# A change to a kernel

A Trainium2 kernel in Tile. Each change is traced through the code before it is run; then its result is given, and at the end why.

## The inputs

From the reference program:

~~~python
D_MODEL = 2048
BATCH = 1
SEQ = 512
DEPTH = 1
N_HEADS = 8
HEAD_DIM = 64
V_DIM = 2 * HEAD_DIM
ATTN_WIDTH = N_HEADS * V_DIM
Q_BLOCK = 128
CONV_CH = 1024
CONV_K = 31
D_FF = 5632
FFN_CONV_K = 3
PLE_DIM = 256
EPS = 1e-6
LN_EPS = 1e-5
Q_COLS = N_HEADS * 2 * HEAD_DIM
K_COLS = N_HEADS * 2 * HEAD_DIM
V_COLS = N_HEADS * V_DIM
GLU_COLS = 2 * CONV_CH
GATE_COLS = 2 * D_MODEL
IN_COLS = Q_COLS + K_COLS + V_COLS + GLU_COLS + GATE_COLS
kernel_name = "hybrid_diffattn_conformer_convffn_block"
_first_inputs = setup_inputs
~~~

The reference program's inputs, by name, type and shape:

~~~text
x: float32 [1, 512, 2048]
p: float32 [1, 1, 512, 256]
g_mix: float32 [1, 2048]
w_in: float32 [1, 2048, 9216]
lam_q1: float32 [1, 64]
lam_k1: float32 [1, 64]
lam_q2: float32 [1, 64]
lam_k2: float32 [1, 64]
g_subln: float32 [1, 128]
w_attn_br: float32 [1, 1024, 2048]
conv_w: float32 [1, 31, 1024]
conv_b: float32 [1, 1024]
ln_g: float32 [1, 1024]
ln_b: float32 [1, 1024]
w_conv_br: float32 [1, 1024, 2048]
w_o: float32 [1, 2048, 2048]
g_ffn: float32 [1, 2048]
w_up: float32 [1, 2048, 11264]
ffn_conv_w: float32 [1, 3, 11264]
ffn_conv_b: float32 [1, 11264]
w_down: float32 [1, 5632, 2048]
g_ple: float32 [1, 2048]
w_ple_gate: float32 [1, 2048, 2048]
w_ple_proj: float32 [1, 256, 2048]
g_final: float32 [2048]
~~~

## The kernel

This version passes the check below.

~~~python
from contextlib import ExitStack
import numpy as np
import concourse.bacc as bacc
import concourse.bass as bass
import concourse.tile as tile
from concourse import mybir
from concourse.bass_utils import run_bass_kernel_spmd
from concourse.masks import make_identity
F32 = mybir.dt.float32
F32R = mybir.dt.float32r
AF = mybir.ActivationFunctionType
ALU = mybir.AluOpType
AX = mybir.AxisListType
P = 128
S = 512
D = 2048
KD = D // P
NH = 8
CC = 1024
KC = CC // P
CK = 31
DFF = 5632
KF = DFF // P
PLE = 256
EPS = 1e-6
LN_EPS = 1e-5
LAM_INIT = 0.8 - 0.6
PARTS = [8, 8, 10, 10, 8]
SLOTS = 80
C_GMIX, C_GFFN, C_GPLE, C_GFIN = 0, 16, 32, 48
C_CW = 64
C_CB = C_CW + KC * CK
C_LG = C_CB + KC
C_LB = C_LG + KC
C_FW = C_LB + KC
C_FB = C_FW + 2 * KF * 3
C_GS = C_FB + 2 * KF
C_LAM = C_GS + 1
NPAR = C_LAM + 256
class Group:
    def __init__(self, w, rhs, evict, tok=False, before=None):
        self.w, self.rhs, self.evict, self.tok, self.before = w, rhs, evict, tok, before
        self.n = w.shape[0]
class Kernel:
    def __init__(self, tc, ctx, t):
        self.tc, self.nc, self.t = tc, tc.nc, t
        pool = lambda name, bufs, **k: ctx.enter_context(tc.tile_pool(name=name, bufs=bufs, **k))
        self.const = pool("const", 1)
        self.slots = pool("slots", SLOTS)
        self.wraw = pool("wraw", 3)
        self.whi = pool("whi", 3)
        self.wlo = pool("wlo", 3)
        self.small = pool("small", 4)
        self.mm = pool("mm", 5, space=bass.MemoryType.PSUM)
        self.aux = pool("aux", 3, space=bass.MemoryType.PSUM)
        self.bg = []
    def A(self, dt=F32):
        return self.slots.tile([P, S], dt, tag="a", name="a")
    def X(self):
        return self.aux.tile([P, S], F32, tag="x", name="x")
    def sm(self, n=4, tag="s"):
        return self.small.tile([P, n], F32, tag=tag + str(n), name="sm")
    def add_bg(self, gen, rate=1):
        self.bg.append((gen, rate))
        return gen
    def pump(self):
        for item in list(self.bg):
            gen, rate = item
            for _ in range(rate):
                try:
                    next(gen)
                except StopIteration:
                    self.bg.remove(item)
                    break
    def drain(self, gen):
        for item in list(self.bg):
            if item[0] is gen:
                for _ in gen:
                    pass
                if item in self.bg:
                    self.bg.remove(item)
    def split(self, src, scale=None):
        nc = self.nc
        hi, lo = self.A(F32R), self.A(F32R)
        if scale is None:
            nc.scalar.activation(hi, src, AF.Copy)
            nc.vector.tensor_tensor(lo, src, hi.bitcast(F32), op=ALU.subtract)
        else:
            nc.scalar.activation(hi, src, AF.Copy, scale=scale)
            nc.vector.scalar_tensor_tensor(lo, src, scale, hi.bitcast(F32), op0=ALU.mult, op1=ALU.subtract)
        return hi, lo
    def colsum(self, acc):
        nc = self.nc
        ps = self.X()
        for j in range(4):
            nc.tensor.matmul(ps[:, j:j + 1], lhsT=acc[:, j * P:(j + 1) * P], rhs=self.ones[:, 0:1], start=True, stop=True)
        return ps[:, 0:4]
    def rsqrt(self, ss, scale, eps):
        nc = self.nc
        v, r, a, r2 = self.sm(), self.sm(), self.sm(), self.sm()
        nc.vector.tensor_scalar(v, ss, scale, eps, op0=ALU.mult, op1=ALU.add)
        nc.gpsimd.tensor_tensor(r, v, self.mhalf, op=ALU.pow)
        nc.vector.tensor_tensor(a, v, r, op=ALU.mult)
        nc.vector.tensor_tensor(a, a, r, op=ALU.mult)
        nc.vector.tensor_scalar(a, a, -0.5, 1.5, op0=ALU.mult, op1=ALU.add)
        nc.vector.tensor_tensor(r2, r, a, op=ALU.mult)
        return r2
    def bcast(self, r):
        nc = self.nc
        d, b, ps = self.A(), self.A(), self.X()
        for j in range(4):
            nc.vector.tensor_scalar(d[:, j * P:(j + 1) * P], self.ident, r[:, j:j + 1], None, op0=ALU.mult)
        nc.tensor.matmul(ps, lhsT=self.ones, rhs=d, start=True, stop=True)
        nc.scalar.activation(b, ps, AF.Copy)
        return b
    def square_add(self, src, acc):
        nc = self.nc
        if acc is None:
            acc = self.A()
            nc.scalar.activation(acc, src, AF.Square)
        else:
            q = self.A()
            nc.scalar.activation(q, src, AF.Square)
            nc.vector.tensor_tensor(acc, acc, q, op=ALU.add)
        return acc
    def run(self, groups):
        nc = self.nc
        chunks = [(g, c) for g in groups for c in range(g.n)]
        raws, preps = {}, {}
        def dma(i):
            if i < len(chunks):
                g, c = chunks[i]
                raw = self.wraw.tile([P, 2, S], F32, tag="w", name="wraw")
                nc.sync.dma_start(out=raw, in_=g.w[c])
                raws[i] = raw
        def prep(i):
            if i < len(chunks):
                raw = raws.pop(i)
                hi = self.whi.tile([P, 2, S], F32R, tag="w", name="whi")
                lo = self.wlo.tile([P, 2, S], F32R, tag="w", name="wlo")
                nc.scalar.activation(hi, raw, AF.Copy)
                nc.vector.tensor_tensor(lo, raw, hi.bitcast(F32), op=ALU.subtract)
                preps[i] = hi, lo
        LD, LP = 3, 1
        yield from self.start(dma, prep, LD, LP)
        for i, (g, c) in enumerate(chunks):
            if i > 0:
                dma(i + LD)
                prep(i + LP)
            if c == 0:
                if g.before:
                    g.before()
                g.ps = [self.mm.tile([P, S], F32, tag="m", name="m") for _ in range(4)]
            wh, wl = preps.pop(i)
            for kk in range(2):
                k = 2 * c + kk
                st, sp = k == 0, k == 2 * g.n - 1
                xh, xl = g.rhs(k)
                for m in range(4):
                    ms = slice(m * P, (m + 1) * P)
                    if g.tok:
                        a = ((xh[:, ms], wh[:, kk]), (xh[:, ms], wl[:, kk]), (xl[:, ms], wh[:, kk]))
                    else:
                        a = ((wh[:, kk, ms], xh), (wh[:, kk, ms], xl), (wl[:, kk, ms], xh))
                    for n, (l, r) in enumerate(a):
                        nc.tensor.matmul(g.ps[m], lhsT=l, rhs=r, start=st and n == 0, stop=sp and n == 2)
            if c == g.n - 1:
                g.evict(g.ps)
            self.pump()
            yield
    def start(self, dma, prep, LD, LP):
        nc, t = self.nc, self.t
        self.xs = []
        xacc = None
        self.par = self.const.tile([P, NPAR], F32, name="par")
        nc.sync.dma_start(out=self.par, in_=t["par"])
        nx = 0
        def loadx():
            nonlocal xacc, nx
            raw = self.wraw.tile([P, 2, S], F32, tag="w", name="xraw")
            nc.sync.dma_start(out=raw, in_=t["xT"][:, 2 * nx:2 * nx + 2, :])
            for kk in range(2):
                k = 2 * nx + kk
                self.xs.append(self.split(raw[:, kk], self.col(C_GMIX + k)))
                xacc = self.square_add(raw[:, kk], xacc)
            nx += 1
        loadx()
        dma(0)
        prep(0)
        self.ident = self.const.tile([P, P], F32, name="ident")
        make_identity(nc, self.ident)
        self.ones = self.const.tile([P, P], F32, name="ones")
        nc.gpsimd.memset(self.ones, 1.0)
        self.mhalf = self.const.tile([P, 4], F32, name="mhalf")
        nc.gpsimd.memset(self.mhalf, -0.5)
        loadx()
        dma(1)
        prep(1)
        for _ in range(KD // 2 - 2):
            loadx()
        for i in range(2, LD + 1):
            dma(i)
        self.xacc = xacc
        self.dist = self.const.tile([P, S], F32, name="dist")
        nc.gpsimd.iota(self.dist, pattern=[[-1, S]], base=384, channel_multiplier=1, allow_small_or_imprecise_dtypes=True)
        nc.gpsimd.affine_select(out=self.dist, in_=self.dist, pattern=[[-1, S]], compare_op=ALU.is_ge, fill=1e37, base=384, channel_multiplier=1)
        lp, ls = self.const.tile([P, 128], F32, name="lamp"), self.sm(2)
        for c in range(2):
            o = C_LAM + 128 * c
            nc.vector.tensor_tensor(lp[:, 64 * c:64 * c + 64], self.par[:, o:o + 64], self.par[:, o + 64:o + 128], op=ALU.mult)
        nc.vector.tensor_reduce(ls, lp.rearrange("p (a b) -> p a b", a=2), axis=AX.X, op=ALU.add)
        le = self.sm(2)
        nc.scalar.activation(le, ls, AF.Exp)
        self.nlam = self.const.tile([P, 1], F32, name="nlam")
        nc.vector.tensor_tensor(self.nlam, le[:, 1:2], le[:, 0:1], op=ALU.subtract)
        nc.vector.tensor_scalar(self.nlam, self.nlam, -LAM_INIT, None, op0=ALU.add)
        self.gsub = self.const.tile([P, 1], F32, name="gsub")
        nc.vector.tensor_scalar(self.gsub, self.col(C_GS), 1.0 - LAM_INIT, None, op0=ALU.mult)
        yield
    def col(self, c):
        return self.par[:, c:c + 1]
    def attention(self):
        nc = self.nc
        units = [(h, i) for h in range(NH) for i in range(4)]
        live = {}
        def scores(h, i):
            q, k = self.q[h], self.k[h]
            w = (i + 1) * P
            if i == 0:
                bias = self.A()
                nc.scalar.activation(bias, self.dist, AF.Copy, scale=-8.0 * 2.0 ** -(h + 1))
                live[h] = bias, self.sm(4, "ss"), self.A()
            bias = live[h][0]
            nm, sums, rc = self.sm(2, "nm"), self.sm(2, "su"), self.sm(2, "rc")
            es = []
            for c in range(2):
                s = self.X()
                cs = slice(64 * c, 64 * c + 64)
                nc.tensor.matmul(s[:, :w], lhsT=q[cs, i * P:(i + 1) * P], rhs=k[cs, :w], start=True, stop=True)
                e = self.A()
                nc.vector.tensor_tensor_reduce(out=e[:, :w], in0=s[:, :w], in1=bias[:, 384 - i * P:S], scale=-0.125, scalar=3.0e38,
                                               op0=ALU.add, op1=ALU.min, accum_out=nm[:, c:c + 1])
                nc.scalar.activation(e[:, :w], e[:, :w], AF.Exp, scale=-1.0, bias=nm[:, c:c + 1], accum_out=sums[:, c:c + 1])
                es.append(e)
            nc.vector.reciprocal(rc, sums)
            nc.vector.tensor_tensor(rc[:, 1:2], rc[:, 1:2], self.nlam, op=ALU.mult)
            nc.vector.tensor_scalar(es[0][:, :w], es[0][:, :w], rc[:, 0:1], None, op0=ALU.mult)
            nc.vector.scalar_tensor_tensor(es[0][:, :w], es[1][:, :w], rc[:, 1:2], es[0][:, :w], op0=ALU.mult, op1=ALU.add)
            live[h, i] = es[0]
        def transposes(h, i):
            a = live.pop((h, i))
            w = (i + 1) * P
            ps, at = self.X(), self.A()
            for b in range(i + 1):
                nc.tensor.transpose(out=ps[:, b * P:(b + 1) * P], in_=a[:, b * P:(b + 1) * P], identity=self.ident)
            nc.scalar.activation(at[:, :w], ps[:, :w], AF.Copy)
            live[h, i] = at
        def values(h, i):
            at = live.pop((h, i))
            ps = self.X()
            hv = slice((h % 4) * P, (h % 4 + 1) * P)
            for b in range(i + 1):
                nc.tensor.matmul(ps[:, :P], lhsT=at[:, b * P:(b + 1) * P], rhs=self.v[h // 4][b][:, hv], start=b == 0, stop=b == i)
            _, ss, o = live[h]
            oi = o[:, i * P:(i + 1) * P]
            nc.scalar.activation(oi, ps[:, :P], AF.Copy)
            sq = self.small.tile([P, P], F32, tag="sq", name="sq")
            nc.scalar.activation(sq, oi, AF.Square, accum_out=ss[:, i:i + 1])
        def finish(h):
            _, ss, o = live.pop(h)
            r = self.rsqrt(ss, 1.0 / P, EPS)
            for i in range(4):
                oi = o[:, i * P:(i + 1) * P]
                nc.vector.tensor_scalar(oi, oi, r[:, i:i + 1], None, op0=ALU.mult)
            yield
            ps, of = self.X(), self.A()
            for i in range(4):
                nc.tensor.transpose(out=ps[:, i * P:(i + 1) * P], in_=o[:, i * P:(i + 1) * P], identity=self.ident)
            nc.scalar.activation(of, ps, AF.Copy, scale=self.gsub)
            self.os[h] = self.split(of)
        fin = []
        n = step = 0
        pend = []
        while n < len(units) or pend or fin:
            for f in list(fin):
                try:
                    next(f)
                except StopIteration:
                    fin.remove(f)
            for p in list(pend):
                age = step - p[0]
                if age == 2:
                    transposes(*p[1])
                if age == 3:
                    values(*p[1])
                    pend.remove(p)
                    if p[1][1] == 3:
                        fin.append(finish(p[1][0]))
            if n < len(units) and units[n][0] in self.q:
                scores(*units[n])
                pend.append((step, units[n]))
                n += 1
            step += 1
            yield
    def conv(self):
        nc = self.nc
        ys = []
        for ct in range(KC):
            while ct not in self.us:
                yield
            u, y = self.us.pop(ct), self.A()
            w = C_CW + ct * CK
            nc.scalar.activation(y, u, AF.Identity, scale=self.col(w + CK - 1), bias=self.col(C_CB + ct))
            for k in range(CK - 2, -1, -1):
                s = CK - 1 - k
                nc.vector.scalar_tensor_tensor(y[:, s:], u[:, :S - s], self.col(w + k), y[:, s:], op0=ALU.mult, op1=ALU.add)
                yield
            ys.append(y)
        acc = self.A()
        nc.vector.tensor_tensor(acc, ys[0], ys[1], op=ALU.add)
        for y in ys[2:]:
            nc.vector.tensor_tensor(acc, acc, y, op=ALU.add)
            yield
        ss = self.colsum(acc)
        mu = self.sm()
        nc.vector.tensor_scalar(mu, ss, 1.0 / CC, None, op0=ALU.mult)
        mb = self.bcast(mu)
        yield
        acc = None
        for y in ys:
            nc.vector.tensor_tensor(y, y, mb, op=ALU.subtract)
            acc = self.square_add(y, acc)
            yield
        rb = self.bcast(self.rsqrt(self.colsum(acc), 1.0 / CC, LN_EPS))
        yield
        for ct, y in enumerate(ys):
            nc.vector.scalar_tensor_tensor(y, y, self.col(C_LG + ct), rb, op0=ALU.mult, op1=ALU.mult)
            sg = self.A()
            nc.scalar.activation(sg, y, AF.Sigmoid, bias=self.col(C_LB + ct))
            nc.vector.scalar_tensor_tensor(y, y, self.col(C_LB + ct), sg, op0=ALU.add, op1=ALU.mult)
            yield
            self.cs[ct] = self.split(y)
            yield
    def build(self):
        nc, t = self.nc, self.t
        wi = t["w_in"]
        groups = []
        self.q, self.k, self.v = {}, {}, {}
        self.os, self.us, self.cs = {}, {}, {}
        rhs_x = lambda k: self.xs[k]
        def stats1():
            self.r1 = self.rsqrt(self.colsum(self.xacc), 1.0 / D, EPS)
            self.rb1 = self.bcast(self.r1)
        def ev_v(half):
            def f(ps):
                if half == 0:
                    stats1()
                vs = []
                for tb in range(4):
                    v = self.A()
                    nc.vector.tensor_scalar(v, ps[tb], self.r1[:, tb:tb + 1], None, op0=ALU.mult)
                    vs.append(v)
                self.v[half] = vs
            return f
        def scaled(ps, rb):
            a = self.A()
            nc.vector.tensor_tensor(a, ps, rb, op=ALU.mult)
            return a
        def ev_qk(h0):
            def f(ps):
                z = [scaled(p, self.rb1) for p in ps]
                for j in range(2):
                    self.k[h0 + j] = z[2 + j]
                    self.q[h0 + j] = z[j]
            return f
        order = [("v", 0), ("qk", 0), ("qk", 2), ("v", 1), ("qk", 4), ("qk", 6)]
        for gi, (kind, a) in enumerate(order):
            if kind == "v":
                groups.append(Group(wi[gi], rhs_x, ev_v(a), tok=True))
            else:
                groups.append(Group(wi[gi], rhs_x, ev_qk(a)))
        def ev_glu(i):
            def f(ps):
                z = [scaled(p, self.rb1) for p in (ps[2], ps[3], ps[0], ps[1])]
                for j in range(2):
                    nc.scalar.activation(z[j], z[j], AF.Sigmoid)
                    nc.vector.tensor_tensor(z[2 + j], z[2 + j], z[j], op=ALU.mult)
                    self.us[2 * i + j] = z[2 + j]
            return f
        for i in range(4):
            groups.append(Group(wi[6 + i], rhs_x, ev_glu(i)))
        ga, gc = {}, {}
        def ev_gate(dst, mg):
            def f(ps):
                for m in range(4):
                    z = scaled(ps[m], self.rb1)
                    nc.scalar.activation(z, z, AF.Sigmoid)
                    dst[4 * mg + m] = z
            return f
        def ev_attn(mg):
            def f(ps):
                for m in range(4):
                    z = ga[4 * mg + m]
                    nc.vector.tensor_tensor(z, ps[m], z, op=ALU.mult)
            return f
        ms = {}
        def ev_conv(mg):
            def chain(zs):
                for m, z in zs:
                    nc.vector.tensor_tensor(z, z, ga.pop(m), op=ALU.add)
                    ms[m] = self.split(z)
                    yield
            def f(ps):
                zs = []
                for m in range(4):
                    z = gc.pop(4 * mg + m)
                    nc.vector.tensor_tensor(z, ps[m], z, op=ALU.mult)
                    zs.append((4 * mg + m, z))
                self.chain(chain(zs))
            return f
        self.chains = []
        for mg in range(4):
            groups.append(Group(wi[10 + mg], rhs_x, ev_gate(ga, mg)))
        for mg in range(4):
            groups.append(Group(t["w_attn"][mg], lambda k: self.os[k], ev_attn(mg),
                                before=(lambda: self.drain(self.g_attn)) if mg == 0 else None))
        for mg in range(4):
            groups.append(Group(wi[14 + mg], rhs_x, ev_gate(gc, mg)))
        def before_conv():
            self.drain(self.g_conv)
            self.xs = None
        for mg in range(4):
            groups.append(Group(t["w_conv"][mg], lambda k: self.cs[k], ev_conv(mg), before=before_conv if mg == 0 else None))
        self.x1, self.hs = {}, {}
        xr = {}
        def load_res(mg):
            def f():
                if mg == 0:
                    self.finish_chains()
                for m in range(4 * mg, 4 * mg + 4):
                    xr[m] = self.A()
                    nc.sync.dma_start(out=xr[m], in_=t["xT"][:, m, :])
            return f
        def ev_res(src, mg, dst, hs, gcol, last):
            def chain():
                for m in range(4 * mg, 4 * mg + 4):
                    self.nacc = self.square_add(dst[m], self.nacc)
                    hs[m] = self.split(dst[m], self.col(gcol + m))
                    yield
                if mg == 3:
                    last()
            def f(ps):
                for m in range(4):
                    z = src[4 * mg + m]
                    nc.vector.tensor_tensor(z, ps[m], z, op=ALU.add)
                    dst[4 * mg + m] = z
                self.chain(chain())
            return f
        self.nacc = None
        def stats(name):
            def f():
                setattr(self, name, self.bcast(self.rsqrt(self.colsum(self.nacc), 1.0 / D, EPS)))
                self.nacc = None
            return f
        for mg in range(4):
            groups.append(Group(t["w_o"][mg], lambda k: ms[k], ev_res(xr, mg, self.x1, self.hs, C_GFFN, stats("rb2")), before=load_res(mg)))
        hid = {}
        def ev_ffn(j0):
            def chain(us):
                for j in range(2):
                    ys = []
                    for u, ch in ((us[j], j0 + j), (us[2 + j], KF + j0 + j)):
                        y = self.A()
                        w = C_FW + 3 * ch
                        nc.scalar.activation(y, u, AF.Identity, scale=self.col(w + 2), bias=self.col(C_FB + ch))
                        for s in (1, 2):
                            nc.vector.scalar_tensor_tensor(y[:, s:], u[:, :S - s], self.col(w + 2 - s), y[:, s:], op0=ALU.mult, op1=ALU.add)
                        ys.append(y)
                        yield
                    yg, yv = ys
                    nc.scalar.activation(yg, yg, AF.Silu)
                    nc.vector.tensor_tensor(yg, yg, yv, op=ALU.mult)
                    hid[j0 + j] = self.split(yg)
                    yield
            def f(ps):
                self.finish_chains()
                self.chain(chain([scaled(p, self.rb2) for p in ps]))
            return f
        def ev_part(mg):
            def f(ps):
                for m in range(4):
                    z = self.x1[4 * mg + m]
                    nc.vector.tensor_tensor(z, ps[m], z, op=ALU.add)
            return f
        def forget():
            self.finish_chains()
            self.hs = None
        h2 = {}
        f0 = 0
        for pi, n in enumerate(PARTS):
            for j in range(f0, f0 + n, 2):
                groups.append(Group(t["w_up"][j // 2], lambda k: self.hs[k], ev_ffn(j)))
            last = pi == len(PARTS) - 1
            for mg in range(4):
                ev = ev_res(self.x1, mg, self.x1, h2, C_GPLE, stats("rb3")) if last else ev_part(mg)
                groups.append(Group(t["w_down"][mg][f0 // 2:(f0 + n) // 2], lambda k, f0=f0: hid[f0 + k], ev,
                                    before=(forget if last else self.finish_chains) if mg == 0 else None))
            f0 += n
        pj, ps_ = {}, []
        def load_p():
            raw = self.wraw.tile([P, 2, S], F32, tag="w", name="praw")
            nc.sync.dma_start(out=raw, in_=t["pT"])
            for k in range(2):
                ps_.append(self.split(raw[:, k]))
        def ev_proj(mg):
            def f(ps):
                for m in range(4):
                    z = self.A()
                    nc.vector.tensor_copy(z, ps[m])
                    pj[4 * mg + m] = z
            return f
        for mg in range(4):
            groups.append(Group(t["w_proj"][mg], lambda k: ps_[k], ev_proj(mg), before=load_p if mg == 0 else None))
        def ev_gate2(mg):
            def chain(zs):
                for m, z in zs:
                    nc.scalar.activation(z, z, AF.Sigmoid)
                    nc.vector.tensor_tensor(z, z, pj.pop(m), op=ALU.mult)
                    nc.vector.tensor_tensor(z, z, self.x1[m], op=ALU.add)
                    self.nacc = self.square_add(z, self.nacc)
                    self.x1[m] = z
                    yield
            def f(ps):
                self.chain(chain([(4 * mg + m, scaled(ps[m], self.rb3)) for m in range(4)]))
            return f
        for mg in range(4):
            groups.append(Group(t["w_gate"][mg], lambda k: h2[k], ev_gate2(mg), before=self.finish_chains if mg == 0 else None))
        self.g_attn = self.add_bg(self.attention())
        self.g_conv = self.add_bg(self.conv(), 4)
        for _ in self.run(groups):
            pass
        self.finish_chains()
        stats("rb4")()
        for m in range(KD):
            z = self.x1[m]
            nc.vector.scalar_tensor_tensor(z, z, self.col(C_GFIN + m), self.rb4, op0=ALU.mult, op1=ALU.mult)
            nc.sync.dma_start(out=t["out"][m], in_=z)
    def chain(self, gen):
        self.chains.append(self.add_bg(gen, 2))
    def finish_chains(self):
        for c in self.chains:
            self.drain(c)
        self.chains = []
def _chunks(w):
    k, m = w.shape
    return np.ascontiguousarray(w.reshape(k // 256, 2, P, m // S, S).transpose(3, 0, 2, 1, 4))
def _cols(v):
    return v.reshape(-1, v.shape[-1] // P, P).transpose(2, 1, 0).reshape(P, -1)
def kernel(x, p, g_mix, w_in, lam_q1, lam_k1, lam_q2, lam_k2, g_subln, w_attn_br, conv_w, conv_b, ln_g, ln_b, w_conv_br,
           w_o, g_ffn, w_up, ffn_conv_w, ffn_conv_b, w_down, g_ple, w_ple_gate, w_ple_proj, g_final):
    wi = w_in[0]
    q, k, v, glu, gates = wi[:, :1024], wi[:, 1024:2048], wi[:, 2048:3072], wi[:, 3072:5120], wi[:, 5120:]
    cols = []
    for kind, a in (("v", 0), ("qk", 0), ("qk", 2), ("v", 512), ("qk", 4), ("qk", 6)):
        if kind == "v":
            cols.append(v[:, a:a + 512])
        else:
            cols += [q[:, a * P:(a + 2) * P], k[:, a * P:(a + 2) * P]]
    for i in range(4):
        cols += [glu[:, 256 * i:256 * i + 256], glu[:, 1024 + 256 * i:1024 + 256 * i + 256]]
    cols.append(gates)
    up = w_up[0].reshape(D, 2, KF // 2, 256).transpose(0, 2, 1, 3).reshape(D, 2 * DFF)
    lam = np.concatenate([lam_q1[0], lam_k1[0], lam_q2[0], lam_k2[0]])
    par = np.concatenate([_cols(g_mix[0]), _cols(g_ffn[0]), _cols(g_ple[0]), _cols(g_final), _cols(conv_w[0]), _cols(conv_b[0]),
                          _cols(ln_g[0]), _cols(ln_b[0]), _cols(ffn_conv_w[0]), _cols(ffn_conv_b[0]), _cols(g_subln[0]),
                          np.broadcast_to(lam, (P, 256))], axis=1)
    arrays = {
        "xT": x[0].T.reshape(KD, P, S).transpose(1, 0, 2),
        "pT": p[0, 0].T.reshape(PLE // P, P, S).transpose(1, 0, 2),
        "par": par,
        "w_in": _chunks(np.concatenate(cols, axis=1)),
        "w_attn": _chunks(w_attn_br[0]),
        "w_conv": _chunks(w_conv_br[0]),
        "w_o": _chunks(w_o[0]),
        "w_up": _chunks(up),
        "w_down": _chunks(w_down[0]),
        "w_gate": _chunks(w_ple_gate[0]),
        "w_proj": _chunks(w_ple_proj[0]),
    }
    arrays = {n: np.ascontiguousarray(a) for n, a in arrays.items()}
    nc = bacc.Bacc("TRN2", target_bir_lowering=False, num_devices=1)
    t = {n: nc.dram_tensor(n, a.shape, F32, kind="ExternalInput").ap() for n, a in arrays.items()}
    t["out"] = nc.dram_tensor("out", (KD, P, S), F32, kind="ExternalOutput").ap()
    with tile.TileContext(nc) as tc, ExitStack() as ctx:
        Kernel(tc, ctx, t).build()
    r = run_bass_kernel_spmd(nc, [arrays], core_ids=[0])
    o = r.results[0]["out"]
    return np.ascontiguousarray(o.reshape(D, S).T).reshape(1, S, D)
~~~

## The check

Each version is built for the chip and then run in the instruction-level simulator with its race detector on. The run must end, and the outputs must be finite and agree with the reference within bounds. A version can fail by a data race, a semaphore race, a deadlock, NaN or inf, wrong values, a read of memory that it has not written, or a refusal by the build. The simulator fills memory that was never written with NaN and refuses most reads of bytes that still belong to an earlier tile. Tile gives a tile its slot at its first write; tiles of one tag take their slots in the order in which the code first writes them, while other ready work may be reordered; a deadlock over slots is found when the kernel is built. The race detector takes semaphore waits and drains, with what follows from them, as order. Queue order serves between TensorE's matmuls and transposes, except in the row-tile case below; on another engine it does not order a compute instruction's write after an earlier compute instruction's read, whatever the distance. It also counts as data races, when nothing orders them, two engines on one PSUM bank and 32-partition quadrant, reads included; two matmuls from different row tiles of one tiling mode into one bank and quadrant; and two Pool instructions in which different Q7 cores both read or both write the same 16 partitions, the cores being counted from each operand's start partition. A wait on an engine's compute instruction covers its earlier compute instructions. Most reads of SBUF or PSUM bytes last written under another tensor's name are refused, padding included.

## Change 1, to the kernel above

~~~diff
--- before.py
+++ after.py
@@ -25,10 +25,13 @@
 EPS = 1e-6
 LN_EPS = 1e-5
 LAM_INIT = 0.8 - 0.6
+LD, LP = 3, 2
 PARTS = [8, 8, 10, 10, 8]
+ALL, TOK_A, TOK_B = slice(0, S), slice(0, 256), slice(256, S)
+LAST = [(4, ALL), (4, ALL), (4, ALL), (4, TOK_A), (2, TOK_B), (2, TOK_B)]
 SLOTS = 80
-C_GMIX, C_GFFN, C_GPLE, C_GFIN = 0, 16, 32, 48
-C_CW = 64
+C_GFFN, C_GPLE, C_GFIN = 0, 16, 32
+C_CW = 48
 C_CB = C_CW + KC * CK
 C_LG = C_CB + KC
 C_LB = C_LG + KC
@@ -38,9 +41,11 @@
 C_LAM = C_GS + 1
 NPAR = C_LAM + 256
 class Group:
-    def __init__(self, w, rhs, evict, tok=False, before=None):
+    def __init__(self, w, rhs, evict, tok=False, before=None, ns=slice(0, S)):
+        self.ns = ns
         self.w, self.rhs, self.evict, self.tok, self.before = w, rhs, evict, tok, before
         self.n = w.shape[0]
+        self.nm = w.shape[3] // P
 class Kernel:
     def __init__(self, tc, ctx, t):
         self.tc, self.nc, self.t = tc, tc.nc, t
@@ -60,6 +65,8 @@
         return self.aux.tile([P, S], F32, tag="x", name="x")
     def sm(self, n=4, tag="s"):
         return self.small.tile([P, n], F32, tag=tag + str(n), name="sm")
+    def load(self, out, in_):
+        self.tc.keep_in_program_order(self.nc.sync.dma_start(out=out, in_=in_))
     def add_bg(self, gen, rate=1):
         self.bg.append((gen, rate))
         return gen
@@ -89,30 +96,49 @@
             nc.scalar.activation(hi, src, AF.Copy, scale=scale)
             nc.vector.scalar_tensor_tensor(lo, src, scale, hi.bitcast(F32), op0=ALU.mult, op1=ALU.subtract)
         return hi, lo
-    def colsum(self, acc):
+    def colsum(self, acc, js=range(4)):
+        nc = self.nc
+        hi, lo = self.split(acc)
+        ps, d, ss = self.X(), self.A(), self.sm()
+        nc.tensor.matmul(ps, lhsT=self.onesr, rhs=hi, start=True, stop=False)
+        nc.tensor.matmul(ps, lhsT=self.onesr, rhs=lo, start=False, stop=True)
+        for j in range(4):
+            nc.vector.tensor_tensor(d[:, j * P:(j + 1) * P], ps[:, j * P:(j + 1) * P], self.ident, op=ALU.mult)
+        nc.vector.tensor_reduce(ss, d.rearrange("p (a b) -> p a b", a=4), axis=AX.X, op=ALU.add)
+        return ss
+    def colsum_now(self, acc, js):
         nc = self.nc
         ps = self.X()
-        for j in range(4):
-            nc.tensor.matmul(ps[:, j:j + 1], lhsT=acc[:, j * P:(j + 1) * P], rhs=self.ones[:, 0:1], start=True, stop=True)
-        return ps[:, 0:4]
-    def rsqrt(self, ss, scale, eps):
-        nc = self.nc
-        v, r, a, r2 = self.sm(), self.sm(), self.sm(), self.sm()
+        for n, j in enumerate(js):
+            nc.tensor.matmul(ps[:, n:n + 1], lhsT=acc[:, j * P:(j + 1) * P], rhs=self.ones[:, 0:1], start=True, stop=True)
+        return ps[:, 0:len(js)]
+    def rsqrt(self, ss, scale, eps, n=4):
+        nc = self.nc
+        v, r, a, r2 = (self.sm(n) for _ in range(4))
         nc.vector.tensor_scalar(v, ss, scale, eps, op0=ALU.mult, op1=ALU.add)
-        nc.gpsimd.tensor_tensor(r, v, self.mhalf, op=ALU.pow)
-        nc.vector.tensor_tensor(a, v, r, op=ALU.mult)
+        nc.gpsimd.tensor_tensor(r, v, self.mhalf[:, :n], op=ALU.pow)
+        nc.vector.scalar_tensor_tensor(a, v, -0.5, r, op0=ALU.mult, op1=ALU.mult)
         nc.vector.tensor_tensor(a, a, r, op=ALU.mult)
-        nc.vector.tensor_scalar(a, a, -0.5, 1.5, op0=ALU.mult, op1=ALU.add)
-        nc.vector.tensor_tensor(r2, r, a, op=ALU.mult)
+        nc.vector.scalar_tensor_tensor(r2, a, 1.5, r, op0=ALU.add, op1=ALU.mult)
         return r2
+    def diag(self, r, n):
+        nc = self.nc
+        d = self.A()
+        for j in range(n):
+            nc.vector.tensor_scalar(d[:, j * P:(j + 1) * P], self.ident, r[:, j:j + 1], None, op0=ALU.mult)
+        return d
     def bcast(self, r):
         nc = self.nc
-        d, b, ps = self.A(), self.A(), self.X()
-        for j in range(4):
-            nc.vector.tensor_scalar(d[:, j * P:(j + 1) * P], self.ident, r[:, j:j + 1], None, op0=ALU.mult)
-        nc.tensor.matmul(ps, lhsT=self.ones, rhs=d, start=True, stop=True)
+        hi, lo = self.split(self.diag(r, 4))
+        ps, b = self.X(), self.A()
+        nc.tensor.matmul(ps, lhsT=self.onesr, rhs=hi, start=True, stop=False)
+        nc.tensor.matmul(ps, lhsT=self.onesr, rhs=lo, start=False, stop=True)
         nc.scalar.activation(b, ps, AF.Copy)
         return b
+    def bcast_now(self, r, n):
+        d, ps = self.diag(r, n), self.X()
+        self.nc.tensor.matmul(ps[:, :n * P], lhsT=self.ones, rhs=d[:, :n * P], start=True, stop=True)
+        return ps
     def square_add(self, src, acc):
         nc = self.nc
         if acc is None:
@@ -127,80 +153,103 @@
         nc = self.nc
         chunks = [(g, c) for g in groups for c in range(g.n)]
         raws, preps = {}, {}
-        def dma(i):
+        def dma(i, kks=(slice(0, 2),)):
             if i < len(chunks):
                 g, c = chunks[i]
-                raw = self.wraw.tile([P, 2, S], F32, tag="w", name="wraw")
-                nc.sync.dma_start(out=raw, in_=g.w[c])
-                raws[i] = raw
-        def prep(i):
+                if i not in raws:
+                    raws[i] = self.wraw.tile([P, 2, S], F32, tag="w", name="wraw")
+                for kk in kks:
+                    self.load(out=raws[i][:, kk, :g.nm * P], in_=g.w[c][:, kk])
+        def prep(i, kks=(slice(0, 2),)):
             if i < len(chunks):
-                raw = raws.pop(i)
-                hi = self.whi.tile([P, 2, S], F32R, tag="w", name="whi")
-                lo = self.wlo.tile([P, 2, S], F32R, tag="w", name="wlo")
-                nc.scalar.activation(hi, raw, AF.Copy)
-                nc.vector.tensor_tensor(lo, raw, hi.bitcast(F32), op=ALU.subtract)
-                preps[i] = hi, lo
-        LD, LP = 3, 1
-        yield from self.start(dma, prep, LD, LP)
+                raw, n = raws[i], chunks[i][0].nm * P
+                if i not in preps:
+                    preps[i] = (self.whi.tile([P, 2, S], F32R, tag="w", name="whi"),
+                                self.wlo.tile([P, 2, S], F32R, tag="w", name="wlo"))
+                hi, lo = preps[i]
+                for kk in kks:
+                    nc.scalar.activation(hi[:, kk, :n], raw[:, kk, :n], AF.Copy)
+                    nc.vector.tensor_tensor(lo[:, kk, :n], raw[:, kk, :n], hi.bitcast(F32)[:, kk, :n], op=ALU.subtract)
+        loadx = self.start(dma, prep)
         for i, (g, c) in enumerate(chunks):
-            if i > 0:
-                dma(i + LD)
-                prep(i + LP)
+            for _ in range(2):
+                next(loadx, None)
+            dma(i + LD)
+            prep(i + LP)
+            raws.pop(i, None)
             if c == 0:
                 if g.before:
                     g.before()
-                g.ps = [self.mm.tile([P, S], F32, tag="m", name="m") for _ in range(4)]
+                g.ps = [self.mm.tile([P, S], F32, tag="m", name="m") for _ in range(g.nm)]
             wh, wl = preps.pop(i)
             for kk in range(2):
                 k = 2 * c + kk
                 st, sp = k == 0, k == 2 * g.n - 1
                 xh, xl = g.rhs(k)
-                for m in range(4):
+                for m in range(g.nm):
                     ms = slice(m * P, (m + 1) * P)
                     if g.tok:
                         a = ((xh[:, ms], wh[:, kk]), (xh[:, ms], wl[:, kk]), (xl[:, ms], wh[:, kk]))
                     else:
-                        a = ((wh[:, kk, ms], xh), (wh[:, kk, ms], xl), (wl[:, kk, ms], xh))
+                        a = ((wh[:, kk, ms], xh[:, g.ns]), (wh[:, kk, ms], xl[:, g.ns]), (wl[:, kk, ms], xh[:, g.ns]))
                     for n, (l, r) in enumerate(a):
-                        nc.tensor.matmul(g.ps[m], lhsT=l, rhs=r, start=st and n == 0, stop=sp and n == 2)
+                        nc.tensor.matmul(g.ps[m][:, :g.ns.stop - g.ns.start], lhsT=l, rhs=r, start=st and n == 0,
+                                         stop=sp and n == 2)
             if c == g.n - 1:
                 g.evict(g.ps)
             self.pump()
-            yield
-    def start(self, dma, prep, LD, LP):
+    def start(self, dma, prep):
         nc, t = self.nc, self.t
-        self.xs = []
-        xacc = None
-        self.par = self.const.tile([P, NPAR], F32, name="par")
-        nc.sync.dma_start(out=self.par, in_=t["par"])
-        nx = 0
-        def loadx():
-            nonlocal xacc, nx
-            raw = self.wraw.tile([P, 2, S], F32, tag="w", name="xraw")
-            nc.sync.dma_start(out=raw, in_=t["xT"][:, 2 * nx:2 * nx + 2, :])
-            for kk in range(2):
-                k = 2 * nx + kk
-                self.xs.append(self.split(raw[:, kk], self.col(C_GMIX + k)))
-                xacc = self.square_add(raw[:, kk], xacc)
-            nx += 1
-        loadx()
-        dma(0)
-        prep(0)
+        gm = self.const.tile([P, KD], F32, name="gm")
+        nc.scalar.dma_start(out=gm, in_=t["g_mix"])
+        warm = self.const.tile([P, 1], F32, name="warm")
+        nc.vector.memset(warm, 0.0)
+        nc.scalar.activation(warm, warm, AF.Exp)
+        self.xs, xr = [], []
+        def load(k):
+            xr.append(self.A())
+            self.load(out=xr[k], in_=t["xT"][:, k, :])
+            self.xs.append(self.split(xr[k], gm[:, k:k + 1]))
+        def rest():
+            for k in range(4, KD):
+                load(k)
+                yield
+        for kk in range(2):
+            load(kk)
+            dma(0, [kk])
+            prep(0, [kk])
+        for k in range(2, 4):
+            load(k)
+        for i in range(1, LD):
+            dma(i)
+            if i < LP:
+                prep(i)
         self.ident = self.const.tile([P, P], F32, name="ident")
         make_identity(nc, self.ident)
         self.ones = self.const.tile([P, P], F32, name="ones")
         nc.gpsimd.memset(self.ones, 1.0)
+        self.onesr = self.const.tile([P, P], F32R, name="onesr")
+        nc.vector.tensor_copy(self.onesr, self.ones)
         self.mhalf = self.const.tile([P, 4], F32, name="mhalf")
         nc.gpsimd.memset(self.mhalf, -0.5)
-        loadx()
-        dma(1)
-        prep(1)
-        for _ in range(KD // 2 - 2):
-            loadx()
-        for i in range(2, LD + 1):
-            dma(i)
-        self.xacc = xacc
+        self.par = self.const.tile([P, NPAR], F32, name="par")
+        def stats():
+            acc = None
+            for k in range(KD):
+                while len(xr) <= k:
+                    yield
+                if k == 8:
+                    self.constants()
+                acc = self.square_add(xr[k], acc)
+                xr[k] = None
+                yield
+            self.r1 = self.rsqrt(self.colsum(acc), 1.0 / D, EPS)
+            self.rb1 = self.bcast(self.r1)
+        self.g_stats = self.add_bg(stats())
+        return rest()
+    def constants(self):
+        nc, t = self.nc, self.t
+        self.load(out=self.par, in_=t["par"])
         self.dist = self.const.tile([P, S], F32, name="dist")
         nc.gpsimd.iota(self.dist, pattern=[[-1, S]], base=384, channel_multiplier=1, allow_small_or_imprecise_dtypes=True)
         nc.gpsimd.affine_select(out=self.dist, in_=self.dist, pattern=[[-1, S]], compare_op=ALU.is_ge, fill=1e37, base=384, channel_multiplier=1)
@@ -216,7 +265,6 @@
         nc.vector.tensor_scalar(self.nlam, self.nlam, -LAM_INIT, None, op0=ALU.add)
         self.gsub = self.const.tile([P, 1], F32, name="gsub")
         nc.vector.tensor_scalar(self.gsub, self.col(C_GS), 1.0 - LAM_INIT, None, op0=ALU.mult)
-        yield
     def col(self, c):
         return self.par[:, c:c + 1]
     def attention(self):
@@ -224,7 +272,7 @@
         units = [(h, i) for h in range(NH) for i in range(4)]
         live = {}
         def scores(h, i):
-            q, k = self.q[h], self.k[h]
+            q, (kh, kl) = self.q[h], self.k[h]
             w = (i + 1) * P
             if i == 0:
                 bias = self.A()
@@ -235,8 +283,9 @@
             es = []
             for c in range(2):
                 s = self.X()
-                cs = slice(64 * c, 64 * c + 64)
-                nc.tensor.matmul(s[:, :w], lhsT=q[cs, i * P:(i + 1) * P], rhs=k[cs, :w], start=True, stop=True)
+                n = max(w, 256)
+                nc.tensor.matmul(s[:, :n], lhsT=q[c][:, i * P:(i + 1) * P], rhs=kh[c][:, :n], start=True, stop=False)
+                nc.tensor.matmul(s[:, :n], lhsT=q[c][:, i * P:(i + 1) * P], rhs=kl[c][:, :n], start=False, stop=True)
                 e = self.A()
                 nc.vector.tensor_tensor_reduce(out=e[:, :w], in0=s[:, :w], in1=bias[:, 384 - i * P:S], scale=-0.125, scalar=3.0e38,
                                                op0=ALU.add, op1=ALU.min, accum_out=nm[:, c:c + 1])
@@ -348,31 +397,50 @@
         self.q, self.k, self.v = {}, {}, {}
         self.os, self.us, self.cs = {}, {}, {}
         rhs_x = lambda k: self.xs[k]
-        def stats1():
-            self.r1 = self.rsqrt(self.colsum(self.xacc), 1.0 / D, EPS)
-            self.rb1 = self.bcast(self.r1)
         def ev_v(half):
             def f(ps):
+                vs = [self.A() for _ in ps]
                 if half == 0:
-                    stats1()
-                vs = []
-                for tb in range(4):
-                    v = self.A()
-                    nc.vector.tensor_scalar(v, ps[tb], self.r1[:, tb:tb + 1], None, op0=ALU.mult)
-                    vs.append(v)
+                    for v, p in zip(vs, ps):
+                        nc.scalar.activation(v, p, AF.Copy)
+                else:
+                    scale_v(vs, ps)
                 self.v[half] = vs
             return f
+        def scale_v(vs, src):
+            for tb in range(4):
+                nc.vector.tensor_scalar(vs[tb], src[tb], self.r1[:, tb:tb + 1], None, op0=ALU.mult)
         def scaled(ps, rb):
             a = self.A()
             nc.vector.tensor_tensor(a, ps, rb, op=ALU.mult)
             return a
         def ev_qk(h0):
             def f(ps):
+                if h0 == 0:
+                    self.drain(self.g_stats)
+                    scale_v(self.v[0], self.v[0])
                 z = [scaled(p, self.rb1) for p in ps]
-                for j in range(2):
-                    self.k[h0 + j] = z[2 + j]
-                    self.q[h0 + j] = z[j]
-            return f
+                self.add_bg(heads(h0, z))
+            return f
+        def heads(h0, z):
+            top, bot = slice(0, 64), slice(64, P)
+            for j in range(2):
+                q, k = z[j], z[2 + j]
+                sq, kh, kl = ([self.A(F32R) for _ in range(2)] for _ in range(3))
+                ql = self.A(F32R)
+                for c, r in enumerate((top, bot)):
+                    nc.scalar.activation(sq[c][r], q[r], AF.Copy)
+                    nc.vector.tensor_tensor(ql[r], q[r], sq[c].bitcast(F32)[r], op=ALU.subtract)
+                    nc.scalar.activation(kh[c][r], k[r], AF.Copy)
+                    nc.vector.tensor_tensor(kl[c][r], k[r], kh[c].bitcast(F32)[r], op=ALU.subtract)
+                yield
+                yield
+                for c, (r, o) in enumerate(((top, bot), (bot, top))):
+                    self.load(out=sq[c][o], in_=ql[r])
+                    self.load(out=kh[c][o], in_=kh[c][r])
+                    self.load(out=kl[c][o], in_=kl[c][r])
+                self.k[h0 + j] = kh, kl
+                self.q[h0 + j] = sq
         order = [("v", 0), ("qk", 0), ("qk", 2), ("v", 1), ("qk", 4), ("qk", 6)]
         for gi, (kind, a) in enumerate(order):
             if kind == "v":
@@ -439,7 +507,7 @@
                     self.finish_chains()
                 for m in range(4 * mg, 4 * mg + 4):
                     xr[m] = self.A()
-                    nc.sync.dma_start(out=xr[m], in_=t["xT"][:, m, :])
+                    self.load(out=xr[m], in_=t["xT"][:, m, :])
             return f
         def ev_res(src, mg, dst, hs, gcol, last):
             def chain():
@@ -492,9 +560,14 @@
                     z = self.x1[4 * mg + m]
                     nc.vector.tensor_tensor(z, ps[m], z, op=ALU.add)
             return f
+        pj, ps_ = {}, []
         def forget():
             self.finish_chains()
             self.hs = None
+            for k in range(2):
+                a = self.A()
+                self.load(out=a, in_=t["pT"][:, k, :])
+                ps_.append(self.split(a))
         h2 = {}
         f0 = 0
         for pi, n in enumerate(PARTS):
@@ -506,12 +579,6 @@
                 groups.append(Group(t["w_down"][mg][f0 // 2:(f0 + n) // 2], lambda k, f0=f0: hid[f0 + k], ev,
                                     before=(forget if last else self.finish_chains) if mg == 0 else None))
             f0 += n
-        pj, ps_ = {}, []
-        def load_p():
-            raw = self.wraw.tile([P, 2, S], F32, tag="w", name="praw")
-            nc.sync.dma_start(out=raw, in_=t["pT"])
-            for k in range(2):
-                ps_.append(self.split(raw[:, k]))
         def ev_proj(mg):
             def f(ps):
                 for m in range(4):
@@ -520,31 +587,59 @@
                     pj[4 * mg + m] = z
             return f
         for mg in range(4):
-            groups.append(Group(t["w_proj"][mg], lambda k: ps_[k], ev_proj(mg), before=load_p if mg == 0 else None))
-        def ev_gate2(mg):
+            groups.append(Group(t["w_proj"][mg], lambda k: ps_[k], ev_proj(mg)))
+        def ev_gate2(m0, ns=slice(0, S)):
             def chain(zs):
                 for m, z in zs:
+                    z = z[:, ns]
+                    x = self.x1[m][:, ns]
                     nc.scalar.activation(z, z, AF.Sigmoid)
-                    nc.vector.tensor_tensor(z, z, pj.pop(m), op=ALU.mult)
-                    nc.vector.tensor_tensor(z, z, self.x1[m], op=ALU.add)
-                    self.nacc = self.square_add(z, self.nacc)
-                    self.x1[m] = z
+                    nc.vector.tensor_tensor(z, z, pj[m][:, ns], op=ALU.mult)
+                    nc.vector.tensor_tensor(z, z, x, op=ALU.add)
+                    if m == 0:
+                        self.nacc = self.A()
+                        nc.scalar.activation(self.nacc, z, AF.Square)
+                    else:
+                        q = self.A()[:, ns]
+                        nc.scalar.activation(q, z, AF.Square)
+                        nc.vector.tensor_tensor(self.nacc[:, ns], self.nacc[:, ns], q, op=ALU.add)
+                    nc.scalar.activation(x, z, AF.Copy, scale=self.col(C_GFIN + m))
                     yield
-            def f(ps):
-                self.chain(chain([(4 * mg + m, scaled(ps[m], self.rb3)) for m in range(4)]))
-            return f
-        for mg in range(4):
-            groups.append(Group(t["w_gate"][mg], lambda k: h2[k], ev_gate2(mg), before=self.finish_chains if mg == 0 else None))
+                if m == KD - 1:
+                    yield from final(ns)
+            def f(ps):
+                zs = []
+                for m, p in enumerate(ps):
+                    z = self.A()
+                    nc.vector.tensor_tensor(z[:, ns], p[:, :ns.stop - ns.start], self.rb3[:, ns], op=ALU.mult)
+                    zs.append((m0 + m, z))
+                self.chain(chain(zs))
+            return f
+        def final(ns):
+            js = range(ns.start // P, ns.stop // P)
+            n = ns.stop - ns.start
+            r = self.rsqrt(self.colsum_now(self.nacc, js), 1.0 / D, EPS, len(js))
+            rb = self.bcast_now(r, len(js))
+            yield
+            for m in range(KD):
+                z = self.x1[m][:, ns]
+                nc.vector.tensor_tensor(z, rb[:, :n], z, op=ALU.mult)
+                nc.sync.dma_start(out=t["out"][m][:, ns], in_=z)
+                if m % 4 == 3:
+                    yield
+        m = 0
+        for nm, ns in LAST:
+            w = t["w_gate"][m // 4]
+            if nm < 4:
+                w = w[:, :, :, m % 4 * P:(m % 4 + nm) * P]
+            groups.append(Group(w, lambda k: h2[k], ev_gate2(m, ns), before=self.finish_chains if m == 0 and not ns.start else None, ns=ns))
+            m += nm
+            if m == KD:
+                m -= 4
         self.g_attn = self.add_bg(self.attention())
-        self.g_conv = self.add_bg(self.conv(), 4)
-        for _ in self.run(groups):
-            pass
+        self.g_conv = self.add_bg(self.conv(), 3)
+        self.run(groups)
         self.finish_chains()
-        stats("rb4")()
-        for m in range(KD):
-            z = self.x1[m]
-            nc.vector.scalar_tensor_tensor(z, z, self.col(C_GFIN + m), self.rb4, op0=ALU.mult, op1=ALU.mult)
-            nc.sync.dma_start(out=t["out"][m], in_=z)
     def chain(self, gen):
         self.chains.append(self.add_bg(gen, 2))
     def finish_chains(self):
@@ -571,12 +666,13 @@
     cols.append(gates)
     up = w_up[0].reshape(D, 2, KF // 2, 256).transpose(0, 2, 1, 3).reshape(D, 2 * DFF)
     lam = np.concatenate([lam_q1[0], lam_k1[0], lam_q2[0], lam_k2[0]])
-    par = np.concatenate([_cols(g_mix[0]), _cols(g_ffn[0]), _cols(g_ple[0]), _cols(g_final), _cols(conv_w[0]), _cols(conv_b[0]),
+    par = np.concatenate([_cols(g_ffn[0]), _cols(g_ple[0]), _cols(g_final), _cols(conv_w[0]), _cols(conv_b[0]),
                           _cols(ln_g[0]), _cols(ln_b[0]), _cols(ffn_conv_w[0]), _cols(ffn_conv_b[0]), _cols(g_subln[0]),
                           np.broadcast_to(lam, (P, 256))], axis=1)
     arrays = {
         "xT": x[0].T.reshape(KD, P, S).transpose(1, 0, 2),
         "pT": p[0, 0].T.reshape(PLE // P, P, S).transpose(1, 0, 2),
+        "g_mix": _cols(g_mix[0]),
         "par": par,
         "w_in": _chunks(np.concatenate(cols, axis=1)),
         "w_attn": _chunks(w_attn_br[0]),
~~~

### Trace

1. The diff, in order.
 - Constants: `LD, LP = 3, 2` becomes global, `LAST` is added, `C_GMIX` goes and every later `par` column moves down 16.
 - `Group` gains `ns` and `nm`; `load` wraps `nc.sync.dma_start` in `keep_in_program_order`.
 - `colsum` and `bcast` become float32r pairs; `colsum_now`, `diag` and `bcast_now` keep fp32; `rsqrt` takes a width and loses one op.
 - `run`: partial `dma`/`prep`, prep two chunks ahead, narrow groups.
 - `start`: `gm`, `warm`, `onesr`, x in "a" tiles, statistics as a background generator, `par` loaded in `constants`.
 - `scores`: two 128-row float32r matmuls per map; `heads` builds `sq`, `kh`, `kl` with on-chip DMAs.
 - `forget` loads `pT`; `ev_gate2` and `final` work on token ranges; host arrays gain `g_mix`.

2. Constants. `C_CW` is 48, then `C_CB` 296, `C_LG` 304, `C_LB` 312, `C_FW` 320, `C_FB` 584, `C_GS` 672, `C_LAM` 673, `NPAR` 929. The host concatenation drops only `g_mix`, so the columns agree: 48 columns of three gains, then the conv weights at 48.

3. Space, since the total is near the limit of about 208 KiB. Slots: 80 x 2048 = 163840. Three weight pools: 9 x 4096 = 36864. Constants rounded to 32 bytes: `par` 3744, `gm` 64, `warm` 32, `ident`, `ones`, `onesr` 1536, `mhalf` 32, `dist` 2048, `lamp` 512, `nlam` and `gsub` 64, together 8032. Small: `sq` 4 x 512 = 2048, and six tags x 4 x 32 = 768. Sum 211552, which is about 1,300 under the limit. PSUM stays 5 + 3 = 8 banks.

4. `rsqrt`: `a = (v * -0.5) * r`, then `a * r = -0.5 v r^2`, then `(a + 1.5) * r`. This is the former Newton step. `self.mhalf[:, :n]` has 4 written columns, and n is 4 or 2.

5. `colsum`: the all-ones matmul puts each token's sum on every partition. `ps * ident` keeps the diagonal of each 128-column block, and the reduce leaves `ss[p, j]` for token 128j + p, the old layout. The second matmul has `start=False` in the same bank after a `start=True` over the same 512 columns, so it accumulates.

6. `run`, slots of the weight pools. Before the loop, raws 0, 1, 2 are loaded and 0, 1 prepared. Trip 0: `dma(3)` takes raw 0's slot, whose readers were issued in `prep(0)`; `prep(2)` takes the third `whi` slot. Trip 1: `prep(3)` takes the slot of chunk 0, whose matmuls were issued on trip 0. On a middle trip i, chunks i, i+1, i+2 fill three slots. On the last, both calls fall outside `len(chunks)`. The narrow groups write `:n` = 256 columns and read `ms` up to 256. Does chunk i find its x? `loadx` steps twice per trip, so after trip i x reaches k = 2i + 5, and `rhs` needs 2i + 1. That closes.

7. Statistics. One square per pump: trips 0 to 14 cover k = 0 to 14, and `self.drain(self.g_stats)` in the eviction of trip 15 does k = 15 and sets `r1`, `rb1` before `scale_v` and `scaled` use them. `constants` runs at k = 8, trip 8. Who reads `par` before that? x uses `gm[:, k:k + 1]`, attention waits for `self.q`, and conv waits for `self.us`. No reader comes earlier.

8. `scores`. With w = 128, n = 256 columns of `kh` are multiplied, and `kh` has all 512 written once both halves are filled. Map 0's stack is q-hi on rows 0-63 and q-lo on 64-127 against k in both halves, giving (qh + ql) kh + (qh + ql) kl. For c = 1 the halves are swapped consistently. The arithmetic is right, provided the lower copies arrive.

9. How are the second halves filled? In `heads`: `sq, kh, kl = ([self.A(F32R) for _ in range(2)] for _ in range(3))` and `ql = self.A(F32R)`. Then `self.load(out=sq[c][o], in_=ql[r])`, `self.load(out=kh[c][o], in_=kh[c][r])` and `self.load(out=kl[c][o], in_=kl[c][r])`. `load` is `self.nc.sync.dma_start(out=out, in_=in_)`, so the issuer is SP, which is HWDGE. No `bitcast(F32)` stands on either side, unlike the vector subtracts a few lines above, which read `sq[c].bitcast(F32)[r]`.

10. Is a float32r-to-float32r copy a plain copy there? The Trainium skill's page "DMA: Bandwidth & Descriptors" lists cast during DMA as a feature of SWDGE (GpSimd) only, and says that a float32r source is read as float32, so that a float32r destination always casts. It adds that this split is enforced at build time. The operand pair here therefore counts as float32 to float32r, on an engine that may not cast. Equal tile dtypes do not close the question; the page names exactly this case.

11. Do other DMAs have the trait? The weight loads go to `wraw`, F32; x, `par`, `gm` and `pT` go to F32 tiles; outputs leave `x1`, F32. The passing version moved float32r data only by ScalarE and VectorE writes. The loads of `heads` are the only ones with a float32r destination, six per head.

12. Is that code reached in tracing? `ev_qk(0)` runs at trip 15 and does `self.add_bg(heads(h0, z))`. The pump of trip 15 runs head 0 to the first `yield`, trip 16 to the second, and trip 17 issues the first `self.load(out=sq[0][bot], in_=ql[top])`. It is unconditional, so it is met while instructions are being traced, ahead of slot scheduling and of any simulated run.

13. The tail, briefly. `LAST` walks m = 0, 4, 8 over all tokens, 12 for tokens 0-255, then resets to 12 and does 12 and 14 for tokens 256-511; the weight slices are columns 0-255 and 256-511 of block 3. `nacc` is written whole at m = 0. `final` runs only in chains ending at m = 15, and the first TOK_B chain of two entries is done within one pump. `rb` stays in an aux bank, while `colsum_now` used another; VectorE takes just one PSUM input in `tensor_tensor(z, rb[:, :n], z)`. `pj[m]` is no longer popped, so both token halves find it. These close.

14. Weighing. Slots, statistics, token ranges and the accumulation groups hold up on the lines traced. The fault is the float32r destination of DMAs issued from SP in `heads`; it is certain on every schedule and comes at build time, before deadlock or races could show. The residual doubt is whether the builder takes equal float32r dtypes as a plain copy. The forecast is a refusal by the build at the first such `dma_start`.

Verdict before the run: the build refuses it (chance of passing: 14 in 100).

### Result

The version was refused by the build.

~~~text
ValueError: only gpsimd can initiate dmas that cast (dtypes that differ, or float32r to float32r), but attempted to cast in_=AP(tensor=Tile(name='a_825', shape=VecI64([128, 512]), dtype=dt.float32r, base_partition=0, manual_sbuf_range=None, manual_base_name=None, donated_from=None), offset=0, ap=[[512, 64], [1, 512]], const_val=None, runtime_checks=(), dep_tracking_offset=None) to out=AP(tensor=Tile(name='a_819', shape=VecI64([128, 512]), dtype=dt.float32r, base_partition=0, manual_sbuf_range=None, manual_base_name=None, donated_from=None), offset=32768, ap=[[512, 64], [1, 512]], const_val=None, runtime_checks=(), dep_tracking_offset=None)
  line 200, in run: self.pump()
  line 78, in pump: next(gen)
  line 439, in heads: self.load(out=sq[c][o], in_=ql[r])
  line 69, in load: self.tc.keep_in_program_order(self.nc.sync.dma_start(out=out, in_=in_))
~~~

## Trying a fix

Steps 9 and 10 found it: the message names float32r to float32r at `self.load(out=sq[c][o], in_=ql[r])`, 64 rows by 512 columns, and its out offset 32768 is row 64. All three loads of `heads` share it; with their float32r dtypes kept, each needs an issuer that may cast, which is GpSimd.

~~~diff
--- before.py
+++ after.py
@@ -437,7 +437,7 @@
                 yield
                 for c, (r, o) in enumerate(((top, bot), (bot, top))):
-                    self.load(out=sq[c][o], in_=ql[r])
-                    self.load(out=kh[c][o], in_=kh[c][r])
-                    self.load(out=kl[c][o], in_=kl[c][r])
+                    nc.gpsimd.dma_start(out=sq[c][o], in_=ql[r])
+                    nc.gpsimd.dma_start(out=kh[c][o], in_=kh[c][r])
+                    nc.gpsimd.dma_start(out=kl[c][o], in_=kl[c][r])
                 self.k[h0 + j] = kh, kl
                 self.q[h0 + j] = sq
~~~

GpSimd is the issuer the message permits, both dtypes stay float32r for the matmuls, and the copied values are already rounded, so a cast leaves them alone. No tile or byte is added. The copies leave `load`, so their order now rests on tile dependencies alone. The build stopped in tracing, so slot pressure is untested: 32 x tiles, 8 value tiles and about four heads of 6 come near 80 with attention's own. That is the main doubt. Chance of passing: 66 in 100.

The patched version passed the check.

The run confirms that GpSimd may issue the six float32r copies per head and that the rest of the change passes with them there; it was not run on a chip. The patch cures the fault for the check. It gives up SP as issuer and `keep_in_program_order` for these copies, so tile dependencies alone order them. The slot pressure named as the main doubt did not end in a deadlock. No other place shows a DMA between float32r tiles.

## Why change 1 failed

The deciding rule is in the message, and the Trainium skill's page "DMA: Bandwidth & Descriptors" gives the reason: a float32r source is read as float32, so a float32r destination always casts, and a cast belongs to GpSimd's queue. Before the change no DMA touched a float32r tile: ScalarE and VectorE alone wrote them, and SP moved only float32 tiles.

On a chip. The build refuses this version, so no program exists and nothing reaches a chip.

The trace in hindsight. The forecast of a refusal was right. Steps 9 and 10 decided it, and step 12 placed the first such copy at trip 17, which fits the traceback through `pump` and `heads`.

The result settles the doubt in step 14: the builder does not take equal float32r dtypes as a plain copy. The failing version was never simulated.

To carry over. When a change adds a DMA, check its two dtypes and the issuing engine: dtypes that differ make it a cast, and a float32r destination counts as a cast even from a float32r source. GpSimd has to issue such a DMA, or its dtypes must not call for a cast.
